# A change to a kernel

A Trainium2 kernel in raw Bass. Each change is traced through the code before it is run; then its result is given, and at the end why.

## The inputs

From the reference program:

~~~python
D_MODEL = 1024
BATCH = 1
SEQ = 256
DEPTH = 2
CTX_LEN = 256
GRID_W = 64
N_MOD = 9
NORM_EPS = 1e-6
D_FF = 2816
ATTN_HEADS = 8
ATTN_KV_HEADS = 2
ATTN_GROUP = ATTN_HEADS // ATTN_KV_HEADS
ATTN_HEAD_DIM = 128
WINDOW = 128
ATTN_BLOCK = 128
ROPE_THETA = 10000.0
GLA_HEADS = 4
GLA_KEY_DIM = 128
GLA_VALUE_DIM = 256
GLA_GATE_RANK = 16
GLA_GATE_TEMP = 16.0
GLA_CHUNK = 64
ATTN_Q_W = ATTN_HEADS * ATTN_HEAD_DIM
ATTN_KV_W = ATTN_KV_HEADS * ATTN_HEAD_DIM
GLA_K_W = GLA_HEADS * GLA_KEY_DIM
GLA_V_W = GLA_HEADS * GLA_VALUE_DIM
CTX_SIDE_COLS = (ATTN_KV_W, ATTN_KV_W, GLA_K_W, GLA_V_W, GLA_GATE_RANK, GLA_GATE_RANK)
QUERY_SIDE_COLS = (ATTN_Q_W, GLA_K_W, GLA_V_W, D_MODEL, D_MODEL)
N_CTX_SIDE = sum(CTX_SIDE_COLS)
IN_COLS = N_CTX_SIDE + sum(QUERY_SIDE_COLS)
kernel_name = 'hybrid_flow_backbone_block'
_drawn_inputs = setup_inputs
def setup_inputs(seed: int = 0) -> dict:
    key = jax.random.key(seed)
    ks = jax.random.split(key, 24)
    f32 = jnp.float32
    def nrm(k, shape, scale):
        return jax.random.normal(k, shape, f32) * scale
    return {
        'x': nrm(ks[0], (BATCH, SEQ, D_MODEL), 1.0),
        'c': nrm(ks[1], (BATCH, D_MODEL), 1.0),
        'ctx': nrm(ks[2], (BATCH, CTX_LEN, D_MODEL), 1.0),
        'c_ctx': nrm(ks[3], (D_MODEL,), 1.0),
        'w_mod': nrm(ks[4], (DEPTH, D_MODEL, N_MOD * D_MODEL), 0.5 * D_MODEL ** -0.5),
        'b_mod': nrm(ks[5], (DEPTH, N_MOD * D_MODEL), 0.02),
        'norm_w': 1.0 + nrm(ks[6], (DEPTH, 3, D_MODEL), 0.02),
        'ffn1_w13': nrm(ks[7], (DEPTH, D_MODEL, 2 * D_FF), D_MODEL ** -0.5),
        'ffn1_w2': nrm(ks[8], (DEPTH, D_FF, D_MODEL), D_FF ** -0.5),
        'ffn2_w13': nrm(ks[9], (DEPTH, D_MODEL, 2 * D_FF), D_MODEL ** -0.5),
        'ffn2_w2': nrm(ks[10], (DEPTH, D_FF, D_MODEL), D_FF ** -0.5),
        'w_in': nrm(ks[11], (DEPTH, D_MODEL, IN_COLS), D_MODEL ** -0.5),
        'q_norm_w': 1.0 + nrm(ks[12], (DEPTH, ATTN_HEAD_DIM), 0.02),
        'k_norm_w': 1.0 + nrm(ks[13], (DEPTH, ATTN_HEAD_DIM), 0.02),
        'attn_sink': nrm(ks[14], (DEPTH, ATTN_HEADS), 0.5),
        'gla_gate_w_fwd': nrm(ks[15], (DEPTH, GLA_GATE_RANK, GLA_K_W), GLA_GATE_RANK ** -0.5),
        'gla_gate_b_fwd': nrm(ks[16], (DEPTH, GLA_K_W), 0.1),
        'gla_gate_w_bwd': nrm(ks[17], (DEPTH, GLA_GATE_RANK, GLA_K_W), GLA_GATE_RANK ** -0.5),
        'gla_gate_b_bwd': nrm(ks[18], (DEPTH, GLA_K_W), 0.1),
        'gla_norm_w': 1.0 + nrm(ks[19], (DEPTH, GLA_VALUE_DIM), 0.02),
        'w_branch_attn': nrm(ks[20], (DEPTH, ATTN_Q_W, D_MODEL), ATTN_Q_W ** -0.5),
        'w_branch_gla': nrm(ks[21], (DEPTH, GLA_V_W, D_MODEL), GLA_V_W ** -0.5),
        'w_out': nrm(ks[22], (DEPTH, D_MODEL, D_MODEL), D_MODEL ** -0.5),
    }
def setup_inputs(seed=0):
    import zlib
    import numpy as np
    out = dict(_drawn_inputs(seed))
    spreads = {}
    factors = {'norm_w': 6.308,
     'q_norm_w': 8.0,
     'k_norm_w': 8.0,
     'attn_sink': 8.0,
     'gla_gate_w_fwd': 2.927,
     'gla_gate_b_fwd': 8.0,
     'gla_gate_w_bwd': 2.771,
     'gla_gate_b_bwd': 8.0,
     'gla_norm_w': 8.0}
    for name, (base, spread) in spreads.items():
        noise = np.random.default_rng([zlib.crc32(name.encode()), seed]).standard_normal(out[name].shape)
        drawn = base * np.exp(spread * noise) if base else spread * noise
        out[name] = jnp.asarray(drawn.astype(out[name].dtype))
    for name, factor in factors.items():
        out[name] = (out[name] * factor).astype(out[name].dtype)
    return out
~~~

## The kernel

This version passes the check below. Parts that the changes do not touch are left out, as marked.

~~~python
from contextlib import ExitStack
import numpy as np
import concourse.bass as bass
import concourse.mybir as mybir
F32 = mybir.dt.float32
F32R = mybir.dt.float32r
U8 = mybir.dt.uint8
ALU = mybir.AluOpType
ACT = mybir.ActivationFunctionType
AX = mybir.AxisListType
P = 128
D = 1024
LN_EXP = "natural_log_exp_and_others"
KT = D // P
S = 256
# ... lines 16 to 20 left out
D_FF = 2816
FT = D_FF // P
GROUPS = FT // 2
HEADS = 8
KVH = 2
GRP = HEADS // KVH
# ... lines 27 to 31 left out
UW = 256
UN = KT * UW
COL = dict(ak=0, av=256, gk=512, gv=1024, lr=2048, aq=2080, gq=3104, gr=3616, ga=4640, gg=5664)
# ... lines 35 to 68 left out
def mod_steps(k):
    first, count = MODS_IN_FFN[k]
    every = [(v, kt) for v in range(first, first + count) for kt in range(KT + (v < LAST_MOD))]
    steps, at = {}, 0
# ... lines 73 to 80 left out
def hybrid_backbone(nc, a, out):
    ctx = ExitStack()
    with ctx:
        def sb(name, shape, dt=F32, stack=ctx):
            return stack.enter_context(nc.sbuf_tensor(name, shape, dt))
        def sem(name):
            return ctx.enter_context(nc.semaphore(name))
        PS = ctx.enter_context(nc.psum_tensor("PS", [P, 8, 512], F32))
# ... lines 89 to 92 left out
        WH = sb("WH", [P, 2, UN], F32R)
# ... lines 94 to 127 left out
        with ExitStack() as r:
            xout = sb("xout", [P, S // P, D], stack=r)
        with ExitStack() as r:
            hidH = sb("hidH", [P, FT, T2], F32R, stack=r)
            hidL = sb("hidL", [P, FT, T2], F32R, stack=r)
# ... lines 133 to 185 left out
        out_in_dram = sem("out_in_dram")
# ... lines 187 to 190 left out
        y_done = sem("y_done")
# ... lines 192 to 199 left out
        gated_y = sem("gated_y")
# ... lines 201 to 269 left out
        ga_raw = sem("ga_raw")
# ... lines 271 to 307 left out
        out_ready = sem("out_ready")
# ... lines 309 to 344 left out
        SLOT = [None, (1, 0), (1, S), (0, 0), (0, S), (1, 0), (1, S), (0, S)]
        SLOT_FREE = [None, 0, 0, 1, 1, 2, 3, 5]
        def level_buf(l, i):
            if l == 0:
                return dq[:, i % 2, :, :]
            b, at = SLOT[i]
            return dq[:, b, :, at:at + S]
# ... lines 352 to 355 left out
        def spare(at):
            return below_sq[:, at:at + 4, S:T2]
        x_tok = [spare(4), spare(8)]
        gate_row, bias_row = spare(12), spare(16)
# ... lines 360 to 366 left out
        def low_rank(t, par, at=0, count=1):
            return t[:, par, :].rearrange("p (k c) -> p k c", k=KT)[:, :, 2 * RANK * at:2 * RANK * (at + count)]
# ... lines 369 to 372 left out
        ADDED = 6
        FULL = [0, 0, 6, 0, 0, 0, 0]
        WAIT_C = [None, 4, 6, 4, 4, None]
        def sum_bank(n, c):
            return (6 if n == 0 else 4) if c else 0
        def norm_tokens(n):
            return T2 if n < 5 else S
        def halves(n):
            cs = range(norm_tokens(n) // S)
# ... lines 382 to 387 stand in the diff
            return KT * (2 * n + c) + kt + 1
        HALF = KT // 2
        def first_raw(u, e, kh):
            return raw[:, e, :].rearrange("p (k f c) -> p f k c", k=KT, f=2)[:, u, kh * HALF:(kh + 1) * HALF]
        def first_cols(t, u, e, kh):
# ... lines 393 to 399 left out
        PAIR_OF = {START[("ffn_in", k)] + f: (f % 2, GROUPS * k + f // 2 + 1) for k in range(2 * DEPTH) for f in range(FT)}
        block = ctx.enter_context(nc.Block())
        @block.sync
        def _(sp):
            sp.dma_start(xin[:, 0:2, :], a["x"][0].rearrange("(t p) d -> p t d", p=P)).then_inc(x_in, 16)
            sp.dma_start(xin[:, 2:4, :], a["ctx"][0].rearrange("(t p) d -> p t d", p=P)).then_inc(ctx_in, 16)
            def load(n, view, shape=KT):
                if n >= 2:
                    sp.wait_ge(lo_ready, 2 * n - 2)
                dst = raw[:, n % 2, :].rearrange("p (k c) -> p k c", k=shape)
                sp.dma_start(dst, view).then_inc(raw_in[n % 2], 16)
            def load_pair(n, f, view):
                if n >= 2:
                    sp.wait_ge(lo_ready, 2 * n - 2)
                dst = raw[:, n % 2, :].rearrange("p (k e c) -> p e k c", k=KT, e=2)
                sp.dma_start(dst[:, 0], view[:, :, f * P:(f + 1) * P]).then_inc(raw_in[n % 2], 16)
                sp.dma_start(dst[:, 1], view[:, :, D_FF + f * P:D_FF + (f + 1) * P]).then_inc(gate_in[f % 2], 16)
            def load_first(kt, part):
                src = a["w_mod"][0][kt * P:(kt + 1) * P, 0:MW].rearrange("p (v e c) -> p e v c", v=2, e=2)[:, part]
                sp.dma_start(first_view(kt, part), src).then_inc(mfirst_in[part][kt], 16)
            def load_mod(p):
                (l, j), kt = divmod(FIRST_MODS + p // KT, N_MOD), p % KT
                if p == KT * (MODS_IN_FFN[1][0] - FIRST_MODS):
                    sp.wait_ge(br_done, 2 * KT)
                if p == KT * (LAST_MOD - FIRST_MODS):
                    sp.wait_ge(br_done, 4 * KT)
                if p < 2:
                    sp.wait_ge(mod_mm, p + 1)
                else:
                    sp.wait_ge(mod_acc, 2 * (p - 1))
                sp.dma_start(mod_buf(p), a["w_mod"][l][kt * P:(kt + 1) * P, j * D:(j + 1) * D]).then_inc(mraw_in[p % 2], 16)
            def load_first_weights(kh):
                for e, landed in ((0, raw_in[kh]), (1, gate_in[kh])):
                    dst = raw[:, e, :].rearrange("p (k c) -> p k c", k=KT)[:, kh * HALF:(kh + 1) * HALF]
                    sp.dma_start(dst, w13_d[0][:, kh * HALF:(kh + 1) * HALF, e * D_FF:e * D_FF + UW]).then_inc(landed, 16)
# ... lines 435 to 440 left out
            sp.dma_start(lmask_f[:], a["c_lmask"]).then_inc(lmask_in, 16)
            sp.dma_start(fold[:], a["c_fold"]).then_inc(fold_in, 16)
            sp.dma_start(negsink[:], a["attn_sink"].rearrange("l h -> (l h)").partition_broadcast(P)).then_inc(const_in, 16)
            for dst, name in ((swap, "c_swap"), (ropeC, "c_cos"), (ropeS, "c_sin"), (amask, "c_amask")):
                sp.dma_start(dst[:], a[name]).then_inc(const_in, 16)
            def load_gates(l):
                sp.wait_ge(gw_zero, l + 1)
                sp.dma_start(gw_raw[0:RANK, 0, :], a["gla_gate_w_fwd"][l]).then_inc(gw_in, 16)
                sp.dma_start(gw_raw[RANK:2 * RANK, 1, :], a["gla_gate_w_bwd"][l]).then_inc(gw_in, 16)
            for k in range(2 * DEPTH):
                l = k // 2
                if k % 2 == 1:
                    n = START[("attn_proj", l)]
                    cols = [COL["av"], COL["ak"]] + [COL["aq"] + j * UW for j in range(4)]
                    for j, c in enumerate(cols):
# ... lines 456 to 464 left out
                    sp.wait_ge(lo_ready, 2 * n - 2)
                    sp.dma_start(low_rank(raw, n % 2), win_d[l][:, :, COL["lr"]:COL["lr"] + 2 * RANK]).then_inc(raw_in[n % 2], 16)
# ... lines 467 to 489 left out
                for f in range(FT + 2):
                    if f < FT:
                        if k or f >= 2:
                            load_pair(n + f, f, w13_d[k])
                    else:
                        load(w2 + f - FT, w2_d[k][:, 2 * (f - FT):2 * (f - FT) + 2, :], 2)
                    if k == 3 and f == 3:
                        sp.wait_ge(m_ready, DEPTH * KT)
                        sp.dma_start(bias_row, a["b_mod"][DEPTH - 1][(N_MOD - 1) * D:N_MOD * D].rearrange("(q c) -> q c", q=4)
                                     .partition_broadcast(P)).then_inc(brow_in, 16)
                    if f >= 2:
                        for p in pieces.get(f if k == 3 else f - 2, ()):
# ... lines 502 to 512 stand in the diff
            nc.gpsimd.memset(qeps, P * EPS)
            nc.gpsimd.memset(epsc[:, 1:2], 1.0).then_inc(eps_ready, 1)
            nc.gpsimd.memset(cst[:], 0.0).then_inc(cst_zero, 1)
            def diffs(l, q):
                T = qtokens(l)
                pool.wait_ge(b_ready, q + 1)
                for d, at in ((0, P - 1), (1, 0)):
                    b = b2[:, d, :].rearrange("p (n m) -> p n m", m=P)
                    ins = nc.gpsimd.tensor_tensor(
                        dq[:, 0, d, :].rearrange("p (n m) -> p n m", m=P),
                        b[:, :, at:at + 1].to_broadcast([P, NTB, P]), b, ALU.subtract)
                ins.then_inc(lv_diff, 1)
                for v, m in enumerate(LEVELS):
# ... lines 526 to 538 left out
            def add_squares(n):
                pool.wait_ge(xn_done, norm_at(n, KT - 1, 0))
                for kt in range(1, ADDED):
# ... lines 542 to 544 left out
                    nc.gpsimd.tensor_tensor(sq[:, 0, S:T2], sq[:, 0, S:T2], sq[:, kt, S:T2], ALU.add).then_inc(sq_add_c, 1)
            def sinks(l, i):
# ... lines 547 to 551 left out
                for e in range(2):
                    pool.wait_ge(at_exp, 2 * (A0 + i) + e + 1)
                    nc.gpsimd.tensor_tensor(small[:, 28 + 2 * e:30 + 2 * e], small[:, 16 + 2 * e:18 + 2 * e], small[:, 24 + 2 * e:26 + 2 * e],
                                            ALU.add).then_inc(at_den, 1)
# ... lines 556 to 566 left out
        def _(act):
# ... lines 568 to 573 left out
            for at, name in ((Q_NORM, "q_norm_w"), (K_NORM, "k_norm_w"), (BIAS_F, "gla_gate_b_fwd"),
                             (BIAS_B, "gla_gate_b_bwd"), (GLA_NORM, "gla_norm_w")):
                src = a[name].rearrange("l (r p) -> (l r) p", p=P)
                act.dma_start(rows[64 + at:64 + at + src.shape[0], 3, :], src).then_inc(rows_in, 16)
# ... lines 578 to 671 left out
            def ffn(k):
# ... lines 673 to 675 left out
                for i in range(GROUPS):
# ... lines 677 to 684 left out
                    if k == 3 and i in (1, 2):
                        act.wait_ge(out_t, i)
                        nc.scalar.copy(x_tok[i - 1], PS[:, 2 + 2 * i:4 + 2 * i, :].rearrange("p a (b c) -> p (a b) c", b=2)).then_inc(xtok_done, 1)
# ... lines 688 to 690 left out
                    nc.scalar.copy(hidH[:, 2 * i:2 * i + 2, 0:T], sg[:, :, 0:T]).then_inc(hid_hi, 1)
# ... lines 692 to 696 left out
            def attn_proj(l):
# ... lines 698 to 701 left out
                def squares(j):
# ... lines 703 to 707 left out
                    for e, (t, T) in enumerate(qk_tiles(l, j)):
# ... lines 709 to 717 left out
                def weighted(j):
# ... lines 719 to 723 left out
                    for e, (t, T) in enumerate(qk_tiles(l, j)):
                        nc.scalar.activation(rotated_buf(j)[:, e, 0:T], PS[:, 2 * (j % 3) + e, 0:T], ACT.Copy,
                                             scale=vecT[:, Q_NORM + l:Q_NORM + l + 1]).then_inc(q_n, 1)
                def q_rsq(g):
                    own = slice(g * GRP * qtokens(l) // P, (g + 1) * GRP * qtokens(l) // P)
# ... lines 729 to 732 left out
                def split(j):
                    for e, (t, T) in enumerate(qk_tiles(l, j)):
# ... lines 735 to 745 left out
                for j in range(3, 6):
                    if j > 3:
                        prep(n + j + 1)
                    if j == 5:
                        q_rsq(0)
                    weighted(j)
# ... lines 752 to 758 stand in the diff
                gate_copy(l, 1, 7)
                gate_copy(l, 2, 6)
            def gate_copy(l, t, bank):
                T = qtokens(l)
                act.wait_ge(half_done, 2 * START[("gate_a", l)] + t + 1)
                if t == 0:
                    act.wait_ge(mod_sum, sum(MODS_IN_FFN[2 * l]) - FIRST_MODS)
                nc.scalar.copy(gate[:, t, 0:T], PS[:, bank, 0:T]).then_inc(ga_raw, 1)
# ... lines 767 to 784 left out
            def attention(l):
# ... lines 786 to 796 left out
                for i, (kv, qb) in enumerate(sets):
# ... lines 798 to 809 left out
                    for t in ended[:-1]:
                        gate_copy(l, t, 7)
# ... lines 812 to 817 left out
                    for t in ended[-1:]:
                        gate_copy(l, t, 7)
# ... lines 820 to 854 left out
            def decay(l, h):
# ... lines 856 to 859 left out
                for d, at in ((0, BIAS_F), (1, BIAS_B)):
                    act.wait_ge(lg_min, 2 * q + d + 1)
                    nc.scalar.activation(b2[:, d, :], PS[:, 4 + d, :], ACT.Abs, bias=vecT[:, at + GH * l + h:at + GH * l + h + 1]).then_inc(lg_abs, 1)
# ... lines 863 to 997 left out
        def _(dve):
# ... lines 999 to 1055 left out
            def first_coefs(part):
# ... lines 1057 to 1059 left out
                nc.vector.scalar_tensor_tensor(coefA[:, own, :], mod[:, KT + part * HALF:KT + (part + 1) * HALF, :], 1.0, nw,
                                               ALU.add, ALU.mult).then_inc(coef_ready, 1)
            def first_scaled(c, k0, k1):
# ... lines 1063 to 1065 left out
                for kt in range(k0, k1):
                    nc.vector.tensor_tensor(sq[:, kt, own], xT[:, kt, own], rstd[:, own], ALU.mult).then_inc(xr_done, 1)
            def first_norm(c, part):
# ... lines 1069 to 1071 left out
                def whole(kt):
                    nc.vector.tensor_scalar(sq[:, kt, own], sq[:, kt, own], coefA[:, kt, c:c + 1], mod[:, kt, c:c + 1],
                                            ALU.mult, ALU.add).then_inc(xn_done, 1)
# ... lines 1075 to 1096 left out
            def mod_row_gate():
                dve.wait_ge(mod_sum, LAST_MOD - 1)
                dve.wait_ge(brow_in, 16)
                nc.vector.tensor_tensor(gate_row, PS[:, 4:6, :].rearrange("p a (b c) -> p (a b) c", b=2), bias_row, ALU.add).then_inc(mod_done, 1)
# ... lines 1101 to 1133 left out
            def norm_coefs(n):
# ... lines 1135 to 1137 left out
                nc.vector.scalar_tensor_tensor(coefA[:], modcol(l, 3 * j + 1), 1.0, nw, ALU.add, ALU.mult).then_inc(coef_ready, 1)
            def norm(n):
# ... lines 1140 to 1142 left out
                def scaled(kt, c):
                    own = slice(c * S, (c + 1) * S)
                    nc.vector.scalar_tensor_tensor(sq[:, kt, own], xT[:, kt, own], coefA[:, kt, c:c + 1], rstd[:, own],
                                                   ALU.mult, ALU.mult).then_inc(xn_done, 1)
                def low(kt, c):
                    own = slice(c * S, (c + 1) * S)
                    dve.wait_ge(h_hi, norm_at(n, kt, c))
                    nc.vector.scalar_tensor_tensor(hL[:, kt, own], sq[:, kt, own], shift[:, kt, c:c + 1],
                                                   hH[:, kt, own].bitcast(F32), ALU.add, ALU.subtract).then_inc(h_ready, 1)
# ... lines 1152 to 1174 left out
            def gate_coefs(n):
                l, j = divmod(n, 3)
                dve.wait_ge(mod_done, MODS_FOR_GATE[n])
                nc.vector.tensor_scalar(coefG[:], modcol(l, 3 * j + 2), 1.0 if j == 1 else 0.5, None, ALU.mult).then_inc(coefg_ready, 1)
            def residual(n, kt, c):
# ... lines 1180 to 1189 left out
                else:
                    k = 2 * (m // 3) + m % 3 // 2
                    at = kt if kt < FULL[n] else kt + c * (KT - FULL[n])
                    if (kt, c) == halves(n)[-1]:
                        dve.wait_ge(half_done, 2 * START[("ffn_out", k)] + 2 * GROUPS)
                    else:
                        dve.wait_ge(y_done, (2 * KT - FULL[1] - 1) * k + at + 1)
                own = slice(c * S, (c + 1) * S)
                nc.vector.scalar_tensor_tensor(xT[:, kt, own], PS[:, kt, own], coefG[:, kt, c:c + 1], xT[:, kt, own],
                                               ALU.mult, ALU.add).then_inc(x_ready, 1)
            def add_squares(n, kt, c=None):
                at = (ADDED - 1) * (n - 1) + kt - 1
                a0, a1 = (0, T2) if c is None else (c * S, (c + 1) * S)
                dve.wait_ge(sq_done, half_at(n, kt, a1 // S - 1))
                if at:
                    dve.wait_ge(sq_add, at)
                nc.vector.tensor_tensor(sq[:, 0, a0:a1], sq[:, 0, a0:a1], sq[:, kt, a0:a1], ALU.add).then_inc(sq_add, 1)
            def ffn(k):
# ... lines 1208 to 1224 left out
                for i in range(GROUPS):
# ... lines 1226 to 1230 left out
                    nc.vector.tensor_tensor(sg[:, 0, 0:T], sg[:, 0, 0:T], PS[:, 2, 0:T], ALU.mult).then_inc(gated_a, 1)
# ... lines 1232 to 1234 left out
                    nc.vector.tensor_tensor(sg[:, 1, 0:T], sg[:, 1, 0:T], PS[:, 3, 0:T], ALU.mult).then_inc(gated_b, 1)
# ... lines 1236 to 1238 left out
                    nc.vector.tensor_tensor(hidL[:, 2 * i:2 * i + 2, 0:T], sg[:, :, 0:T],
                                            hidH[:, 2 * i:2 * i + 2, 0:T].bitcast(F32), ALU.subtract).then_inc(hid_lo, 1)
# ... lines 1241 to 1257 left out
            def attn_proj(l):
# ... lines 1259 to 1263 left out
                def k_normed():
                    for e in range(2):
                        dve.wait_ge(qk_rs, 2 * l + e + 1)
                        nc.vector.scalar_tensor_tensor(qn[:, e, :], PS[:, 2 + e, :], vecT[:, K_NORM + l:K_NORM + l + 1], qrs[:, e, :],
                                                       ALU.mult, ALU.mult).then_inc(qk_n, 1)
# ... lines 1269 to 1289 left out
                def sines(j):
                    if l == 0:
                        shuffled(j)
                    for e, (t, T) in enumerate(qk_tiles(l, j)):
                        dve.wait_ge(qk_swap, t + 1)
                        partner = PS[:, 2 * (j % 3) + e, 0:S] if l else qt[:, e, 1, :]
                        nc.vector.tensor_tensor(qt[:, e, 1, :], partner, ropeS[:], ALU.mult).then_inc(qk_parts, 1)
                def rotated(j):
                    for e, (t, T) in enumerate(qk_tiles(l, j)):
                        dve.wait_ge(qk_parts, t + 1)
                        nc.vector.tensor_tensor(rotated_buf(j)[:, e, 0:S], qt[:, e, 0, :], qt[:, e, 1, :], ALU.add).then_inc(qk_rot, 1)
# ... lines 1301 to 1331 left out
            def maxima(l, i):
# ... lines 1333 to 1335 left out
                for e in range(2):
                    done, two = 2 * (A0 + i) + e, slice(2 * e, 2 * e + 2)
                    dve.wait_ge(at_score, done + 1)
                    if qb < 2:
                        other = PS[:, two, (1 - qb) * P:(2 - qb) * P]
                        nc.vector.tensor_tensor(other, other, amask[:, qb:qb + 1, :].to_broadcast([P, 2, P]), ALU.add).then_inc(at_masked, 1)
# ... lines 1342 to 1344 left out
                    at = HEADS * l + GRP * kv + 2 * e
                    ns = negsink[:, at:at + 2]
                    by = head_scales(l)[:, GRP * kv + 2 * e:GRP * kv + 2 * e + 2, qb]
                    nc.vector.scalar_tensor_tensor(small[:, 8 + 2 * e:10 + 2 * e], small[:, two], -1.0, by, ALU.mult, ALU.mult).then_inc(at_negmax, 1)
# ... lines 1349 to 1352 left out
            def scale(l, i):
                A0, (kv, qb) = set0[l], SETS[l][i]
                k0, nkb = keys(qb)
                for e in range(2):
# ... lines 1357 to 1361 left out
                    nc.vector.tensor_scalar(prob[:, g, 0:nkb * P], prob[:, g, 0:nkb * P], small[:, 28 + g:29 + g], None,
                                            ALU.mult).then_inc(at_prob, 1)
            def attention(l):
# ... lines 1365 to 1370 left out
                def result(i):
                    kv, qb = sets[i]
                    dve.wait_ge(at_yh, A0 + i + 1)
                    heads, cols = slice(GRP * kv, GRP * (kv + 1)), slice(qb * P, (qb + 1) * P)
                    nc.vector.tensor_tensor(actL[:, heads, cols], PS[:, 6, :].rearrange("p (g q) -> p g q", g=GRP),
                                            actH[:, heads, cols].bitcast(F32), ALU.subtract).then_inc(at_yl, 1)
# ... lines 1377 to 1407 left out
            def branch_g(l):
# ... lines 1409 to 1413 left out
                for t in range(KT):
# ... lines 1415 to 1418 left out
                    nc.vector.tensor_tensor(mpart[:, t % 2, 0:T], gate[:, t, 0:T], PS[:, t, 0:T], ALU.mult).then_inc(br_part, 1)
                    dve.wait_ge(br_part, KT * l + t + 1)
                    nc.vector.tensor_tensor(merged[:, t, 0:T], merged[:, t, 0:T], mpart[:, t % 2, 0:T], ALU.add).then_inc(br_done, 1)
# ... lines 1422 to 1426 left out
            def decay_min(l, h):
                q = GH * l + h
                dve.wait_ge(lg_done, q + 1)
                for d, at in ((0, BIAS_F), (1, BIAS_B)):
                    nc.vector.tensor_scalar(dq[:, 0, d, :], PS[:, 4 + d, :], vecT[:, at + GH * l + h:at + GH * l + h + 1], 0.0,
                                            ALU.add, ALU.min).then_inc(lg_min, 1)
# ... lines 1433 to 1443 left out
            def gla_head(l, h, n):
# ... lines 1445 to 1453 left out
                nc.vector.tensor_tensor(dq[:, 0, :, :], dq[:, 0, :, :], kk, ALU.mult).then_inc(lv_prod, 1)
# ... lines 1455 to 1461 left out
                def state(which):
# ... lines 1463 to 1469 left out
                    nc.vector.scalar_tensor_tensor(st[:, which, :], st[:, which - 1, :], dec[:, d, blk:blk + 1], src,
                                                   ALU.mult, ALU.add).then_inc(st_step, 1)
                def level_prod(i):
                    dve.wait_ge(lv_exp, c + i + 1)
                    nc.vector.tensor_tensor(level_buf(l, i), level_buf(l, i), gkq[:, pr, :, 0:T], ALU.mult).then_inc(lv_prod, 1)
# ... lines 1475 to 1481 left out
                def branch_a(j):
# ... lines 1483 to 1487 left out
                    nc.vector.tensor_tensor(merged[:, t, 0:T], gate[:, t, 0:T], PS[:, 2 + j % 2, 0:T], ALU.mult).then_inc(br_done, 1)
# ... lines 1489 to 1528 left out
                nc.vector.tensor_tensor(dq[:, 0, :, 0:T], dq[:, 0, :, 0:T], qq, ALU.mult).then_inc(lv_prod, 1)
# ... lines 1530 to 1547 left out
                for b in range(nb):
                    ins = nc.vector.tensor_scalar(on[:, b // 2, b % 2 * DV:b % 2 * DV + DV], PS[:, 6 + b // 2, b % 2 * DV:b % 2 * DV + DV],
                                                  small[:, 40 + b:41 + b], None, ALU.mult)
# ... lines 1551 to 1557 left out
                for e in range(2):
                    w = vecT[:, GLA_NORM + 2 * l + e:GLA_NORM + 2 * l + e + 1]
                    nc.vector.scalar_tensor_tensor(sgr[:, pr, e, 0:T], PS[:, 6 + e, 0:T], w, sgr[:, pr, e, 0:T], ALU.mult, ALU.mult).then_inc(yg_f, 1)
# ... lines 1561 to 1595 left out
            for l in range(DEPTH):
                if l:
                    norm(3 * l)
                if l == 0:
                    dve.wait_ge(const_in, 16 * 5)
                    nc.vector.tensor_scalar(negsink[:], negsink[:], -1.0, None, ALU.mult)
# ... lines 1602 to 1605 left out
                attn_proj(l)
                attention(l)
                gla(l)
                branch_g(l)
                out_proj(l)
                norm(3 * l + 2)
# ... lines 1612 to 1625 stand in the diff
            def mm3(o, wh, wl, ah, al, start, stop, rest=False):
                mm(o, wh, ah, start=start, stop=False, skip_group_check=rest)
                mm(o, wh, al, start=False, stop=False, skip_group_check=rest)
                return mm(o, wl, ah, start=False, stop=stop, skip_group_check=rest)
            def weights(par):
                return (WH[:, par, :].rearrange("p (k c) -> p k c", k=KT), WL[:, par, :].rearrange("p (k c) -> p k c", k=KT))
            def unit_cols(n, bank, rh, rl, T, tiles=2, step=1, between=None):
                wh, wl = weights(n % 2)
                for m in range(tiles):
                    cols, o = slice(m * P, (m + 1) * P), PS[:, bank + m * step, 0:T]
                    pe.wait_ge(hi_ready, 2 * n + (m if tiles == 2 else 1) + 1)
                    for kt in range(KT):
                        mm(o, wh[:, kt, cols], rh[:, kt, 0:T], start=kt == 0, stop=False)
                        mm(o, wh[:, kt, cols], rl[:, kt, 0:T], start=False, stop=False)
# ... lines 1640 to 1642 left out
                    for kt in range(KT):
                        ins = mm(o, wl[:, kt, cols], rh[:, kt, 0:T], start=False, stop=kt == KT - 1)
# ... lines 1645 to 1649 left out
            def tile_cols(n, m, bank, rh, rl, T, k0=0, k1=KT):
                wh, wl = weights(n % 2)
                cols, o = slice(m * P, (m + 1) * P), PS[:, bank, 0:T]
                if k0 == 0:
                    pe.wait_ge(hi_ready, 2 * n + m + 1)
                for kt in range(k0, k1):
                    mm(o, wh[:, kt, cols], rh[:, kt, 0:T], start=kt == 0, stop=False)
                    mm(o, wh[:, kt, cols], rl[:, kt, 0:T], start=False, stop=False)
                if k0 == 0:
                    pe.wait_ge(lo_ready, 2 * n + m + 1)
                for kt in range(k0, k1):
                    ins = mm(o, wl[:, kt, cols], rh[:, kt, 0:T], start=False, stop=kt == KT - 1)
                if k1 == KT:
                    ins.then_inc(half_done, 1)
            def cols_high(n, kt, c, bank, step=1):
                wh, wl = weights(n % 2)
                own = slice(c * S, (c + 1) * S)
                for m in range(2):
                    cols, o = slice(m * P, (m + 1) * P), PS[:, bank + m * step, own]
                    mm(o, wh[:, kt, cols], hH[:, kt, own], start=kt == 0, stop=False)
                    mm(o, wl[:, kt, cols], hH[:, kt, own], start=False, stop=False)
            def cols_low(n, kt, c, end, bank, step=1):
                wh, own = weights(n % 2)[0], slice(c * S, (c + 1) * S)
                for m in range(2):
                    ins = mm(PS[:, bank + m * step, own], wh[:, kt, m * P:(m + 1) * P], hL[:, kt, own], start=False, stop=kt == KT - 1)
                    if end:
                        ins.then_inc(half_done, 1)
            def rows_high(n, kt, c):
                wh, wl = weights(n % 2)
                for b in (2 * c, 2 * c + 1):
                    o, ah = PS[:, (0, 1, 4, 5)[b], 0:UW], hH[:, kt, b * P:(b + 1) * P]
                    mm(o, ah, wh[:, kt, :], start=kt == 0, stop=False)
                    mm(o, ah, wl[:, kt, :], start=False, stop=False)
            def rows_low(n, kt, c, end):
                wh = weights(n % 2)[0]
                for b in (2 * c, 2 * c + 1):
                    ins = mm(PS[:, (0, 1, 4, 5)[b], 0:UW], hL[:, kt, b * P:(b + 1) * P], wh[:, kt, :], start=False, stop=kt == KT - 1)
                if end:
                    ins.then_inc(half_done, 2)
            def first_two(norm, high, low, bank, way):
                n, cs = next_units(norm)[0], norm_tokens(norm) // S
                wh, wl = weights((n + 1) % 2)
                pe.wait_ge(lo_ready, 2 * n + 2)
                for c in range(cs):
                    own = slice(c * S, (c + 1) * S)
# ... lines 1695 to 1702 left out
                    for m in range(2):
                        cols, o = slice(m * P, (m + 1) * P), PS[:, bank + m * way, own]
                        pe.wait_ge(hi_ready, 2 * n + 2 + m + 1)
                        for kt in range(KT):
                            mm(o, wh[:, kt, cols], hH[:, kt, own], start=kt == 0, stop=False)
                            mm(o, wh[:, kt, cols], hL[:, kt, own], start=False, stop=False)
                        pe.wait_ge(lo_ready, 2 * n + 2 + m + 1)
                        for kt in range(KT):
                            ins = mm(o, wl[:, kt, cols], hH[:, kt, own], start=False, stop=kt == KT - 1)
# ... lines 1712 to 1715 left out
            def first_group(part, c, tiles, between=None):
                kts = range(part * HALF, (part + 1) * HALF)
                hi, lo = (hi_ready, lo_ready) if part else (first_hi, first_lo)
                def sweep(u, m, w, h, start=False, stop=False):
                    own = slice(c * S, (c + 1) * S)
                    for kt in kts:
                        pe.wait_ge(h_ready if h is hL else h_hi, first_at(kt, c))
                        ins = mm(PS[:, 2 + u - 2 * m, own], weights(u)[w][:, kt, m * P:(m + 1) * P], h[:, kt, own],
                                 start=start and kt == 0, stop=stop and kt == KT - 1, skip_group_check=c > 0)
# ... lines 1725 to 1750 left out
            def unit_rows(n, bank, between=None):
                pe.wait_ge(hi_ready, 2 * n + 2)
                wh, wl = weights(n % 2)
# ... lines 1754 to 1811 left out
            def sums(n, c, tiles=None):
                own = slice(c * S, (c + 1) * S)
# ... lines 1814 to 1843 left out
            def ffn(k):
# ... lines 1845 to 1850 left out
                for f in range(2, FT):
# ... lines 1852 to 1856 left out
                        steps[1] = mod_total_gate
                    unit_cols(n + f, 2 + f % 2, hH, hL, T, step=-2, between=steps)
                n = START[("ffn_out", k)]
                def down(g, e, m, a0=0, a1=T):
                    f = 2 * g + e
                    wh = WH[:, (n + g) % 2, :].rearrange("p (k c) -> p k c", k=2)
# ... lines 1863 to 1875 stand in the diff
                        pe.wait_ge(hid_lo, g0 + g + 1)
                        for e in range(2):
                            pe.wait_ge(lo_ready, 2 * (n + g) + e + 1)
                            for b in range(4):
                                ins = down_rows(g, e, b)
                            ins.then_inc(half_done, 1)
# ... lines 1882 to 1890 stand in the diff
                for e in range(2):
                    pe.wait_ge(lo_ready, 2 * n + e + 1)
                    for m in (6, 7):
                        down(0, e, m)
                pe.wait_ge(mod_done, sum(MODS_IN_FFN[k]))
# ... lines 1896 to 1935 left out
            def bank_read(l, j):
                if l:
                    pe.wait_ge(qk_parts, tile0 * l + 2 * j)
                elif j == 1:
                    pe.wait_ge(qk_n, 2)
                else:
                    pe.wait_ge(q_n, 2 * (j - 1))
                    pe.wait_ge(q_sq, 2 * (j - 1))
            def scores(l, i):
                A0, (kv, qb) = set0[l], SETS[l][i]
                k0, nkb = keys(qb)
# ... lines 1947 to 1953 stand in the diff
                for g in range(GRP):
                    q = slice(qb * P, (qb + 1) * P)
                    ins = mm3(PS[:, g, 0:nkb * P], actH[:, GRP * kv + g, q], actL[:, GRP * kv + g, q],
                              kH[:, kv, kc], kL[:, kv, kc], True, True)
                    if g % 2:
                        ins.then_inc(at_score, 1)
            def attn_proj(l):
# ... lines 1961 to 1968 left out
                def q_sums(g):
# ... lines 1970 to 1973 left out
                    for u in range(4):
                        lanes = slice(32 * u, 32 * u + 32)
                        ins = mm(PS[lanes, 6, g * w:(g + 1) * w], fold[:, lanes], parts[:, u], start=True, stop=True)
                    ins.then_inc(q_tot, 1)
                def swaps(j):
                    if l == 0:
                        return
                    for e, (t, T) in enumerate(qk_tiles(l, j)):
# ... lines 1982 to 1991 left out
                swaps(2)
                bank_read(l, 1)
                unit_cols(n + 4, 2, hH, hL, qtokens(l))
                swaps(3)
                q_sums(0)
# ... lines 1997 to 2007 stand in the diff
            def gate_cols(l, t, bank, k0=0, k1=KT):
                tile_cols(START[("gate_a", l)] + t // 2, t % 2, bank, hH, hL, qtokens(l), k0, k1)
            def attention(l):
                A0, sets = set0[l], SETS[l]
                def turns(i, blocks):
# ... lines 2013 to 2018 left out
                def values(i, blocks):
                    kv, qb = sets[i]
                    k0, nkb = keys(qb)
                    for b in blocks:
                        pe.wait_ge(at_ptl, blocks0(l, i) + b + 1)
                        kb = k0 // P + b
                        v = slice(kv * P, (kv + 1) * P)
# ... lines 2026 to 2028 left out
                def gates(steps):
                    for t, a0, a1 in steps:
                        if a0 == 0:
                            pe.wait_ge(ga_raw, KT * l + t)
                        gate_cols(l, t, 7, a0, a1)
                for i, (kv, qb) in enumerate(sets):
# ... lines 2035 to 2037 left out
                    if i == 0:
                        bank_read(l, 5)
# ... lines 2040 to 2052 left out
                    else:
                        pe.wait_ge(ga_raw, KT * l + 3)
# ... lines 2055 to 2060 left out
            def rank_cols(l, k0, k1):
                n = START[("gla_proj", l)]
                both, wh = low_rank(WH, n % 2, 0, 2), low_rank(WH, n % 2)
                if k0 == 0:
                    pe.wait_ge(lo_ready, 2 * n + 2)
                for kt in range(k0, k1):
                    mm(PS[0:4 * RANK, LR_BANK, :], both[:, kt, :], hH[:, kt, :], start=kt == 0, stop=kt == KT - 1)
                    ins = mm(PS[0:2 * RANK, LR_BANK, :], wh[:, kt, :], hL[:, kt, :], start=False, stop=kt == KT - 1, skip_group_check=True)
# ... lines 2069 to 2099 left out
            def gla_head(l, h, n):
# ... lines 2101 to 2143 left out
                if l == 0:
                    unit_rows(n, 0, [diagonal, hats, lv[1], lv[2]])
                    at = {5: lv[3], 10: lv[4], 13: updates, 16: lv[5], 22: lv[6], 28: lv[7]}
                else:
                    unit_rows(n, 0, [nothing, diagonal, hats, lv[1]])
                    at = {3: lv[2], 7: lv[3], 11: lv[4], 14: updates, 16: lv[5], 21: lv[6], 26: lv[7]}
# ... lines 2150 to 2204 left out
            def out_proj(l):
                T = qtokens(l)
                n = START[("out", l)]
                wh, wl = weights(n % 2)
                def high(e, k0, k1):
                    cols = slice(e * P, (e + 1) * P)
# ... lines 2211 to 2243 left out
                wh, wl = weights(u % 2)
# ... lines 2245 to 2272 left out
def shape_constants():
    p = np.arange(P)
    tok = np.arange(S)
# ... lines 2276 to 2303 left out
~~~

## The check

Each version is built for the chip and then run in the instruction-level simulator with its race detector on. The run must end, and the outputs must be finite and agree with the reference within bounds. A version can fail by a data race, a semaphore race, a deadlock, NaN or inf, wrong values, a read of memory that it has not written, or a refusal by the build. The simulator fills memory that was never written with NaN and refuses most reads of bytes that still belong to an earlier tile.

## Change 1, to the kernel above

~~~diff
--- before.py
+++ after.py
@@ -382,6 +382,7 @@
             return [(kt, c) for kt in range(FULL[n]) for c in cs] + [(kt, c) for c in cs for kt in range(FULL[n], KT)]
         def half_at(n, kt, c):
             return sum(len(halves(m)) for m in range(n)) + halves(n).index((kt, c)) + 1
+        OUT_PARTS = [(0, 0, 512), (0, 512, 512), (1, 0, 512), (1, 512, 256), (1, 768, 256)]
         def adds_c(n):
             return (ADDED - 1) * (n - n // 3)
         def norm_at(n, kt, c):
@@ -502,11 +503,11 @@
                             load_mod(p)
                 for g in range(2, GROUPS):
                     load(w2 + g, w2_d[k][:, 2 * g:2 * g + 2, :], 2)
-            for b in range(4):
-                tok, own = b // 2, slice(b % 2 * 512, (b % 2 + 1) * 512)
+            for b, (tok, c0, cols) in enumerate(OUT_PARTS):
+                own = slice(c0, c0 + cols)
                 sp.wait_ge(out_ready, b + 1)
                 sp.dma_start(out[0][tok * P:(tok + 1) * P, own], xout[:, tok, own]).then_inc(out_in_dram, 16)
-            sp.wait_ge(out_in_dram, 16 * 4)
+            sp.wait_ge(out_in_dram, 16 * len(OUT_PARTS))
         @block.gpsimd
         def _(pool):
             nc.gpsimd.memset(epsc[:, 0:1], EPS)
@@ -752,7 +753,7 @@
                     squares(j)
                     split(j - 1)
                 prep(n + 7)
-                gate_copy(l, 0, 0)
+                gate_copy(l, 0, 7)
                 split(5)
                 q_rsq(1)
                 exps(l, 0)
@@ -1612,14 +1613,14 @@
                 ffn(2 * l + 1)
             dve.wait_ge(mod_done, MODS)
             dve.wait_ge(xtok_done, 2)
-            for b in range(4):
-                tok, own, q = b // 2, slice(b % 2 * 512, (b % 2 + 1) * 512), 2 * (b % 2)
+            for b, (tok, c0, cols) in enumerate(OUT_PARTS):
+                q, nq, at = c0 // 256, cols // 256, c0 % 512
                 dve.wait_ge(y_done, (2 * KT - FULL[1] - 1) * 3 + b + 1)
-                o = xout[:, tok, own].rearrange("p (q c) -> p q c", q=2)
-                nc.vector.scalar_tensor_tensor(o, PS[:, 4 + b, :].rearrange("p (q c) -> p q c", q=2), 0.5, gate_row[:, q:q + 2, :],
-                                               ALU.mult, ALU.mult).then_inc(gated_y, 1)
+                o = xout[:, tok, c0:c0 + cols].rearrange("p (q c) -> p q c", q=nq)
+                y = PS[:, 4 + 2 * tok + c0 // 512, at:at + cols].rearrange("p (q c) -> p q c", q=nq)
+                nc.vector.scalar_tensor_tensor(o, y, 0.5, gate_row[:, q:q + nq, :], ALU.mult, ALU.mult).then_inc(gated_y, 1)
                 dve.wait_ge(gated_y, b + 1)
-                nc.vector.tensor_tensor(o, o, x_tok[tok][:, q:q + 2, :], ALU.add).then_inc(out_ready, 1)
+                nc.vector.tensor_tensor(o, o, x_tok[tok][:, q:q + nq, :], ALU.add).then_inc(out_ready, 1)
         @block.tensor
         def _(pe):
             mm = nc.tensor.matmul
@@ -1863,13 +1864,14 @@
                     wl = WL[:, (n + g) % 2, :].rearrange("p (k c) -> p k c", k=2)
                     return mm3(PS[:, m, a0:a1], wh[:, e, m * P:(m + 1) * P], wl[:, e, m * P:(m + 1) * P],
                                hidH[:, f, a0:a1], hidL[:, f, a0:a1], f == 0, f == FT - 1, a0 > 0)
-                def down_rows(g, e, b):
-                    f, tok, own = 2 * g + e, slice(b // 2 * P, (b // 2 + 1) * P), slice(b % 2 * 512, (b % 2 + 1) * 512)
+                def down_rows(g, e, b, c0=0, cols=512):
+                    f, tok, own = 2 * g + e, slice(b // 2 * P, (b // 2 + 1) * P), slice(b % 2 * 512 + c0, b % 2 * 512 + c0 + cols)
+                    o = PS[:, 4 + b, c0:c0 + cols]
                     wh = WH[:, (n + g) % 2, :].rearrange("p (k c) -> p k c", k=2)[:, e, own]
                     wl = WL[:, (n + g) % 2, :].rearrange("p (k c) -> p k c", k=2)[:, e, own]
-                    mm(PS[:, 4 + b, :], hidH[:, f, tok], wh, start=f == 0, stop=False)
-                    mm(PS[:, 4 + b, :], hidH[:, f, tok], wl, start=False, stop=False)
-                    return mm(PS[:, 4 + b, :], hidL[:, f, tok], wh, start=False, stop=f == FT - 1)
+                    mm(o, hidH[:, f, tok], wh, start=f == 0, stop=False, skip_group_check=cols < 512)
+                    mm(o, hidH[:, f, tok], wl, start=False, stop=False, skip_group_check=cols < 512)
+                    return mm(o, hidL[:, f, tok], wh, start=False, stop=f == FT - 1, skip_group_check=cols < 512)
                 if k == 3:
                     pe.wait_ge(mod_done, MODS)
                     for g in range(GROUPS - 1):
@@ -1882,9 +1884,9 @@
                     g = GROUPS - 1
                     pe.wait_ge(hid_lo, g0 + g + 1)
                     pe.wait_ge(lo_ready, 2 * (n + g) + 2)
-                    for b in range(4):
+                    for tok, c0, cols in OUT_PARTS:
                         for e in range(2):
-                            ins = down_rows(g, e, b)
+                            ins = down_rows(g, e, 2 * tok + c0 // 512, c0 % 512, cols)
                         ins.then_inc(y_done, 1)
                     return
                 pe.wait_ge(hid_lo, g0 + 1)
@@ -1947,7 +1949,6 @@
                 pe.wait_ge(qk_ready, tile0 * l + 2 + GRP * (kv + 1))
                 if i == 0:
                     bank_read(l, 4)
-                    pe.wait_ge(ga_raw, KT * l + 1)
                 else:
                     pe.wait_ge(at_exp, 2 * (A0 + i))
                 kc = slice(k0, k0 + nkb * P)
@@ -1997,11 +1998,11 @@
                 bank_read(l, 2)
                 unit_cols(n + 5, 4, hH, hL, qtokens(l))
                 swaps(4)
-                bank_read(l, 3)
-                gate_cols(l, 0, 0)
+                gate_cols(l, 0, 7)
                 swaps(5)
                 q_sums(1)
                 scores(l, 0)
+                pe.wait_ge(ga_raw, KT * l + 1)
                 gate_cols(l, 1, 7)
                 pe.wait_ge(q_ln, 2 * (l + 1))
                 gate_cols(l, 2, 6)
~~~

### Trace

1. The diff, hunk by hunk.
   - `OUT_PARTS` is added: five (tok, c0, cols) parts.
   - sync: the output loop runs five times over `xout` slices, waits `out_ready` b+1, and ends on `out_in_dram` 16*5.
   - scalar: `gate_copy(l, 0, 0)` becomes `gate_copy(l, 0, 7)`, so it reads PSUM bank 7.
   - vector: the final loop reads slices of banks 4 to 7, sub-bank ones only in bank 7, and `gated_y` and `out_ready` count to 5.
   - tensor, `down_rows`: takes `c0, cols`, with `skip_group_check` when cols < 512.
   - tensor, last group: iterates over `OUT_PARTS` and increments `y_done` five times.
   - tensor, `scores`: drops the `ga_raw` wait for i == 0.
   - tensor, `attn_proj`: drops `bank_read(l, 3)`, writes gate tile 0 to bank 7, and waits `ga_raw` before gate tile 1.

2. Do the parts tile the output? Token tile 0 has columns 0:512 and 512:1024. Token tile 1 has 0:512, 512:768 and 768:1024. These are disjoint and complete. Five DMAs give 80, and the final wait is 16 * 5 = 80. Only the full total is used, so completion order among the DMAs does not matter.

3. Shapes in the vector loop.
   - b=0: q=0, nq=2, bank 4, columns 0:512.
   - b=2: q=0, nq=2, bank 6.
   - b=3: c0=512, q=2, nq=1, bank 4+2+1=7, columns 0:256.
   - b=4: c0=768, q=3, nq=1, bank 7, columns 256:512.

   `gate_row[:, 3:4, :]` and `x_tok[1][:, 3:4, :]` lie inside four rows of 256. Each instruction has one PSUM input and an SBUF output, which is legal on VectorE. The in-place add waits `gated_y` b+1 and therefore sees its producer. Nothing is wrong in the indexing.

4. Counts on `y_done`. The base is 15*3 = 45, and the waits are 46 to 50. The k == 3 branch gives five increments, one after the second `e` of each part. Every threshold has its producer. Nothing printed after the k == 3 branch uses a further `y_done` value.

5. Do the bank 7 halves compute the right sums? Groups 0 to 9 accumulate the full 512 columns, with `start=f == 0` only there. In the last group f = 20 and 21, so `start` is False for both halves and no written bits are cleared. Weights use columns 512:768 then 768:1024. The sums are complete when their part's increment fires. Values are right if accesses do not collide.

6. Gate tile 0 in bank 7: who still uses that bank? PE order is `unit_cols(n + 5, 4, ...)`, `swaps(4)`, `gate_cols(l, 0, 7)`. Q tiles go to banks 4,5 / 0,1 / 2,3 / 4,5, and `q_sums` goes to bank 6. The k sums' bank is in left-out lines. If they used bank 7, `bank_read(l, 1)` waits `qk_n` 2 at l = 0. Those are k_normed results, which wait `qk_rs`, made from the sums. At l = 1 it waits `qk_parts` for the k tiles, which come after that norm. Residual reads of bank 7 precede the norm that feeds hH. No printed reader remains, though the left-out lines could hold another.

7. Does the removed `bank_read(l, 3)` expose banks 0 and 1? `scores(l, 0)` writes banks 0 to 3 after `bank_read(l, 4)`. At l = 0 that needs `q_n` and `q_sq` >= 6, covering j = 2, 3, 4. At l = 1 it needs `qk_parts` at 8 above the base. Bank 0 no longer holds a gate tile, so the removed `ga_raw` wait guarded nothing else printed there.

8. Does gate tile 1 overwrite tile 0 in bank 7? `pe.wait_ge(ga_raw, KT * l + 1)` now stands just before `gate_cols(l, 1, 7)`, and `gate_copy(l, 0, 7)` increments `ga_raw` on reading. ACT reaches that copy before `split(5)`, needing `half_done` from gate tile 0, which PE issues before `scores`. No cycle appears, and the copy is ordered.

9. Now the tail as concurrent engines.
   - PE part 3: two values of `e` times three matmuls into `PS[:, 7, 0:256]`, then `ins.then_inc(y_done, 1)`, bringing it to 49.
   - PE part 4: immediately six matmuls into `PS[:, 7, 256:512]`.
   - DVE at b=3: `dve.wait_ge(y_done, 49)`, then it reads `PS[:, 7, 0:256]`.

   Does anything hold PE until that read is over? Between parts there is no wait in the `for tok, c0, cols in OUT_PARTS` loop. Does anything hold DVE until part 4 is done? Its threshold is 49, not 50. So the DVE read and the PE writes are unordered in the same bank, over all 128 partitions.

10. Do disjoint columns excuse it? The Trainium skill's page "PSUM — Partial Sum Buffer" says a TensorE write and a VectorE access to one bank and quadrant collide even at disjoint columns, with no arbitration, and that guarding is by bank. Before the change each of banks 4 to 7 had one part, and its `y_done` followed its last matmul, so this overlap did not exist.

11. Does the passing code show the same unordered pattern? The residual reads half banks by `c`, and `down(..., a0, a1)` can write halves, but the loop and waits of that order are in left-out lines. Printed code does separate accesses by bank. `sum_bank` gives c = 0 and c = 1 different banks although their columns differ. In `decay`, ACT waits `lg_min` before reading bank 4+d, where DVE only read that bank and the Abs needs no result of it. Those choices fit bank-level ordering.

12. Weighing. Gate relocation, counts, indices and accumulation flags close on the printed lines. The split of bank 7 leaves DVE's b=3 read against PE's part 4 matmuls with no order. Part 4 starts right as part 3's increment fires, so overlap is the expected schedule. The forecast is a PSUM bank conflict at the tail. The residual doubt is whether the detector counts banks or bytes.

Verdict before the run: it fails with a data race (chance of passing: 23 in 100).

### Result

The version failed with a data race.

~~~text
PsumBankConflict: PSUM bank conflict (core 0): DVE READ(PS) and the earlier PE WRITE(PS) both use PSUM bank 7, partitions 0-31, and nothing orders them: the earlier instruction is PE instruction #11881 and engine DVE is only synchronized with PE instructions through #11875.
Prior Instruction I-21686 :  PE Matmult out=[dt.float32@PS_set+3840:[[4096, 128], [1, 256]]] in=[dt.float32r@WH_set+3840:[[4096, 128], [1, 256]], dt.float32r@hidL_set+10880:[[11264, 128], [1, 128]]] start_tensor_calc=False stop_tensor_calc=True tile_size=(128, 128) tile_position=(0, 0)  update:S[y_done]++1
Current Instruction I-7976 : DVE TensorScalarPtr wait:S[y_done]>=49 out=[dt.float32@xout_set+1536:[[2048, 128], [1, 256]]] in=[dt.float32@PS_set+3584:[[4096, 128], [1, 256]], 0.5, dt.float32@below_sq_set+7424:[[11264, 128], [1, 256]]] op0=AluOpType.mult reverse0=False op1=AluOpType.mult reverse1=False apply_transpose=False is_tensor_scalar_addr=False is_scalar_tensor_tensor=True is_tensor_tensor_scan=False negate_second_output=False  update:S[gated_y]++1
~~~

## Trying a fix

Step 9 found this fault: PE #11881, the last of the six part-4 matmuls, writes bank 7 from +3840, while DVE's read from +3584 waits only for y_done 49, which covers PE through #11875. PE must wait for that read's gated_y, 4, before part 4.

~~~diff
--- before.py
+++ after.py
@@ -1886,4 +1886,6 @@
                     pe.wait_ge(lo_ready, 2 * (n + g) + 2)
                     for tok, c0, cols in OUT_PARTS:
+                        if c0 % 512:
+                            pe.wait_ge(gated_y, len(OUT_PARTS) - 1)
                         for e in range(2):
                             ins = down_rows(g, e, 2 * tok + c0 // 512, c0 % 512, cols)
~~~

Only the part at column 768 takes the wait. DVE's fourth gated_y comes from the b=3 read, which needs y_done 49, already issued by PE, so no cycle arises; the fifth follows y_done 50. Bank 7 is then used in turns. The reported instruction stands at the tail, so the moved gate tile probably ran clean. A use of gated_y in left-out lines or wrong values would be the remaining risk. Chance of passing: 92 in 100.

The patched version stopped with an error in the simulator.

~~~text
RuntimeError: Attempt to read from psum tensor PS but that data is in the middle of an accumulation group. 
~~~

### A second try, on top of the first

The first try held: the bank conflict is gone, and a fault that it hid now shows. The message calls data read from PS mid-group; it names no bank or instruction. Groups 0 to 9 open bank 7's group 512 columns wide, with the check on. In the last group `cols < 512` skips the check for both halves, so part 3's stop at f = 21 likely never closes that group before DVE's b=3 read. `down` skips only where `a0 > 0`: its first piece stays checked, and only the later piece runs outside the group. `down_rows` needs the same rule, `c0 > 0`. Then the columns 0:256 stop the group normally, columns 256:512 add without a check, and every 512-wide call stays checked. Dropping the skip for both halves would make part 4 continue a closed group.

~~~diff
--- before.py
+++ after.py
@@ -1870,7 +1870,7 @@
                     wh = WH[:, (n + g) % 2, :].rearrange("p (k c) -> p k c", k=2)[:, e, own]
                     wl = WL[:, (n + g) % 2, :].rearrange("p (k c) -> p k c", k=2)[:, e, own]
-                    mm(o, hidH[:, f, tok], wh, start=f == 0, stop=False, skip_group_check=cols < 512)
-                    mm(o, hidH[:, f, tok], wl, start=False, stop=False, skip_group_check=cols < 512)
-                    return mm(o, hidL[:, f, tok], wh, start=False, stop=f == FT - 1, skip_group_check=cols < 512)
+                    mm(o, hidH[:, f, tok], wh, start=f == 0, stop=False, skip_group_check=c0 > 0)
+                    mm(o, hidH[:, f, tok], wl, start=False, stop=False, skip_group_check=c0 > 0)
+                    return mm(o, hidL[:, f, tok], wh, start=False, stop=f == FT - 1, skip_group_check=c0 > 0)
                 if k == 3:
                     pe.wait_ge(mod_done, MODS)
~~~

Part 3 now ends the group with a checked stop, and part 4 follows the rule that `down` uses for its later columns. Neither half starts a group at f = 20 or 21, so sums are unchanged, and the gated_y wait still keeps bank 7 in turns. The risk is that a checked 256-column stop does not close a group opened 512 wide; the calls of `down` that would show it are left out. Chance of passing: 82 in 100.

The patched version passed the check.

The run confirms the two edits together: the wait on `gated_y` orders bank 7, and `c0 > 0` lets the read pass the group check. It was not run on a chip. The patch cures the fault; part 4's matmuls give up their overlap with the b = 3 read. "PE must wait" is false: DVE waiting for `y_done` 50 at b = 3 would order the pair too. The second edit alone changes only which matmuls the group check looks at: the sums and the semaphores stay the same, so it satisfies the check and cures nothing that a chip would meet. That `down` shows how a group closes rested on left-out calls.

## Why change 1 failed

The deciding rule, from the message and the Trainium skill's page "PSUM — Partial Sum Buffer", is that the accesses of two engines must be ordered per bank and quadrant, whatever the columns. Before the change each of banks 4 to 7 had one part, whose increment followed its last matmul.

The second fault was one of group bookkeeping. The simulator refuses a read of PSUM data whose accumulation group is still open. The runs fit the reading that a stop given with `skip_group_check` does not close the group, while the checked stop of the first half does, although the group was opened 512 columns wide. Before the change every stop in `down_rows` was checked. The skill page gives `last_mm` no observable effect on hardware, so this second fault belongs to the check.

The first could harm a chip if the two accesses overlap in time: the page reports `PSUM_COLLISION` for a TensorE write beside a VectorE read of one bank and quadrant, and readers mostly get wrong data. This version was not run on one.

The trace in hindsight. The trace reached the cause of the first failure: step 9 decided it, and step 10 supplied the bank rule. It missed the second. Step 5 looked at the start flags and the written bits but not at what `skip_group_check` does to the stop, so step 12 is false in saying that the accumulation flags close: the first patched run was refused for an open group.

Step 3 is false in "Each instruction has one PSUM input": `scalar_tensor_tensor` has one, while the `tensor_tensor` add reads `o` and `x_tok`, so it has none. Its legality finding stands.

The doubt in step 12, whether the detector counts banks or bytes, is settled in favour of banks. Step 6 rested partly on left-out lines about other users of bank 7. The patched version keeps gate tile 0 in bank 7, the removed `bank_read(l, 3)` and the moved `ga_raw` wait, so the findings of steps 6 to 8 hold under this check.

To carry over. When a PSUM bank's result is split into column parts with separate completion increments, check that the reader of the first part is ordered against the matmuls of the later part, since the guard is per bank and quadrant and disjoint columns do not help. For the simulator's group check, see also that a stop which it sees closes the group before the first read; the skill page says that hardware allows a synchronised read of a partial sum.
